# A change to a kernel

A Trainium2 kernel in Tile. Each change is traced through the code before it is run; then its result is given, and at the end why.

## The inputs

From the reference program:

~~~python
D_MODEL = 2048
BATCH = 1
SEQ = 256
DEPTH = 1
D_MIX = D_MODEL
HEAD_DIM = 128
ATT_HEADS = (D_MIX // 2) // HEAD_DIM
D_ATT = ATT_HEADS * HEAD_DIM
D_RNN = D_MIX - D_ATT
RNN_BLOCKS = 8
RNN_BLOCK = D_RNN // RNN_BLOCKS
CONV_WIDTH = 4
LRU_C = 8.0
Q_BLOCK = 128
COL_Q = 0
COL_K = COL_Q + D_ATT
COL_V = COL_K + D_ATT
COL_F = COL_V + D_ATT
COL_RX = COL_F + ATT_HEADS
COL_RG = COL_RX + D_RNN
D_IN_PROJ = COL_RG + D_RNN
N_GROUPS = 4
EXPERTS_PER_GROUP = 8
N_EXPERTS = N_GROUPS * EXPERTS_PER_GROUP
TOP_K_INNER = 2
D_EXPERT = D_MODEL // 8
D_PLE = 256
FORGET_BIAS_INIT = 2.0
EPS = 1e-6
kernel_name = "hymba_fox_rglru_hmoe_layer"
_drawn_inputs = setup_inputs
def setup_inputs(seed: int = 0) -> dict:
    key = jax.random.key(seed)
    ks = jax.random.split(key, 32)
    f32 = jnp.float32
    def nrm(k, shape, scale):
        return jax.random.normal(k, shape, f32) * scale
    def gain(k, shape):
        return 1.0 + 0.02 * jax.random.normal(k, shape, f32)
    u = jax.random.uniform(ks[12], (DEPTH, D_RNN), f32, 0.9, 0.999)
    s_lam = u ** (1.0 / LRU_C)
    lru_lambda = jnp.log(s_lam) - jnp.log1p(-s_lam)
    return {
        "x": nrm(ks[0], (BATCH, SEQ, D_MODEL), 1.0),
        "p": nrm(ks[1], (DEPTH, BATCH, SEQ, D_PLE), 1.0),
        "mix_norm": gain(ks[2], (DEPTH, D_MODEL)),
        "w_in": nrm(ks[3], (DEPTH, D_MODEL, D_IN_PROJ), D_MODEL ** -0.5),
        "b_forget": FORGET_BIAS_INIT + 0.1 * jax.random.normal(ks[4], (DEPTH, ATT_HEADS), f32),
        "q_norm": gain(ks[5], (DEPTH, HEAD_DIM)),
        "k_norm": gain(ks[6], (DEPTH, HEAD_DIM)),
        "conv_w": nrm(ks[7], (DEPTH, CONV_WIDTH, D_RNN), CONV_WIDTH ** -0.5),
        "conv_b": nrm(ks[8], (DEPTH, D_RNN), 0.02),
        "w_rec_gate": nrm(ks[9], (DEPTH, RNN_BLOCKS, RNN_BLOCK, RNN_BLOCK), RNN_BLOCK ** -0.5),
        "b_rec_gate": nrm(ks[10], (DEPTH, D_RNN), 0.02),
        "w_in_gate": nrm(ks[11], (DEPTH, RNN_BLOCKS, RNN_BLOCK, RNN_BLOCK), RNN_BLOCK ** -0.5),
        "b_in_gate": nrm(ks[13], (DEPTH, D_RNN), 0.02),
        "lru_lambda": lru_lambda,
        "w_out": nrm(ks[14], (DEPTH, D_MIX, D_MODEL), D_MIX ** -0.5),
        "ffn_norm": gain(ks[15], (DEPTH, D_MODEL)),
        "w_router_group": nrm(ks[16], (DEPTH, D_MODEL, N_GROUPS), D_MODEL ** -0.5),
        "w_router_expert": nrm(ks[17], (DEPTH, D_MODEL, N_EXPERTS), D_MODEL ** -0.5),
        "w_expert_gate": nrm(ks[18], (DEPTH, N_EXPERTS, D_MODEL, D_EXPERT), D_MODEL ** -0.5),
        "w_expert_up": nrm(ks[19], (DEPTH, N_EXPERTS, D_MODEL, D_EXPERT), D_MODEL ** -0.5),
        "w_expert_down": nrm(ks[20], (DEPTH, N_EXPERTS, D_EXPERT, D_MODEL), D_EXPERT ** -0.5),
        "ple_norm": gain(ks[21], (DEPTH, D_MODEL)),
        "w_ple_gate": nrm(ks[22], (DEPTH, D_MODEL, D_MODEL), D_MODEL ** -0.5),
        "w_ple_up": nrm(ks[23], (DEPTH, D_PLE, D_MODEL), D_PLE ** -0.5),
    }
def setup_inputs(seed=0):
    import zlib
    import numpy as np
    out = dict(_drawn_inputs(seed))
    spreads = {}
    factors = {'mix_norm': 3.762,
     'q_norm': 6.427,
     'k_norm': 6.849,
     'b_rec_gate': 8.0,
     'b_in_gate': 8.0,
     'ffn_norm': 2.916,
     'ple_norm': 8.0}
    for name, (base, spread) in spreads.items():
        noise = np.random.default_rng([zlib.crc32(name.encode()), seed]).standard_normal(out[name].shape)
        drawn = base * np.exp(spread * noise) if base else spread * noise
        out[name] = __import__('jax').numpy.asarray(drawn.astype(out[name].dtype))
    for name, factor in factors.items():
        out[name] = (out[name] * factor).astype(out[name].dtype)
    return out
~~~

## The kernel

This version passes the check below. Parts that the changes do not touch are left out, as marked.

~~~python
from collections import deque
from contextlib import ExitStack
import concourse.bass as bass
import concourse.tile as tile
from concourse import bass_utils, mybir
from concourse.bass import ds, ts
from concourse.masks import make_identity
from concourse._compat import with_exitstack
F32 = mybir.dt.float32
F32R = mybir.dt.float32r
BF16 = mybir.dt.bfloat16
I32 = mybir.dt.int32
U32 = mybir.dt.uint32
AF = mybir.ActivationFunctionType
ALU = mybir.AluOpType
AX = mybir.AxisListType
PSUM = bass.MemoryType.PSUM
P = 128
S = 256
D = 2048
KT = D // P
NH = 8
DH = 128
NE = 32
CAP = 64
# ... lines 26 to 31 left out
LIGHT = 32
HEAVY = 4
ROUNDS = tuple((128 * r, 64, (2 * r, 2 * r + 1)) for r in range(HEAVY // 2)) + tuple(
    (64 * HEAVY + 32 * (j - HEAVY), LIGHT, tuple(range(j, j + 4))) for j in range(HEAVY, NE, 4))
SLOTS = 128 * len(ROUNDS)
BLOCKS = ((0, 512), (512, 512), (1024, 512), (1536, 256), (1792, 256))
FIXED = 4
STAGE1 = tuple((CAP, (j, j + 1)) for j in range(0, FIXED + HEAVY, 2)) + tuple(
# ... lines 40 to 55 left out
def hymba_layer_kernel(ctx, tc, x, xT, gains, w_in, w_f, rnn_v, w_gates, qk_g, b_f, w_out,
# ... lines 57 to 63 left out
    tps = psum1.enter_context(tc.tile_pool(name="tps", bufs=4, space=PSUM))
    slots = deque([ring] * RING)
    def slot():
        pool = slots.popleft()
        slots.append(pool)
        return pool.tile([P, 2048], F32, tag="w", name="wchunk")
# ... lines 70 to 73 left out
    def bank(pool, tag):
        return pool.tile([P, 512], F32, tag=tag, name=tag)
# ... lines 76 to 84 left out
    order = ExitStack()
    order.enter_context(tc.manual_schedule(engines={mybir.EngineType.SP}))
# ... lines 87 to 92 left out
    wk = w1.enter_context(tc.tile_pool(name="wk", bufs=1, side="right"))
# ... lines 94 to 111 left out
    def X(kt):
# ... lines 113 to 123 left out
    for _ in range(WARM):
# ... lines 125 to 138 left out
        for tb in range(2):
            nc.sync.dma_start(h[:, tb, :], x[tb * P:(tb + 1) * P, :])
        ss = wk.tile([P, 2], F32, name="ss")
        for tb in range(2):
# ... lines 143 to 145 left out
        ps = bank(tps, "t")
        for tb in range(2):
# ... lines 148 to 158 left out
    def proj_chT(nb, mid=None):
        ps = [bank(acc, "acc") for _ in range(2)]
        for kc in range(4):
# ... lines 162 to 170 left out
            for j in range(4):
# ... lines 172 to 174 left out
                for blk in range(4):
                    o = ps[blk // 2][:, (blk % 2) * S:(blk % 2 + 1) * S]
                    cs = slice(blk * P, (blk + 1) * P)
                    first = kt == 0 and blk % 2 == 0
                    last = kt == KT - 1 and blk % 2 == 1
# ... lines 180 to 184 left out
        ps = [bank(acc, "acc") for _ in range(2)]
# ... lines 186 to 274 left out
    def forget():
# ... lines 276 to 285 left out
        ps = bank(tps, "t")
        for kt in range(KT):
# ... lines 288 to 294 left out
        ps = bank(tps, "t")
# ... lines 296 to 312 left out
        pt = bank(tps, "t")
        for tb in range(2):
# ... lines 315 to 317 left out
    def normed(ps, nm):
        ss = wk.tile([P, 2, 4], F32, tag="qss", name="qss", bufs=2)
        for tb in range(2):
# ... lines 321 to 324 left out
        sc = wk.tile([P, 2, 4], F32, tag="qsc", name="qsc", bufs=2)
# ... lines 326 to 336 left out
        for tb in range(2):
# ... lines 338 to 342 left out
        for tb in range(2):
            nc.tensor.transpose(qk[:, tb * P:(tb + 1) * P], qn[:, tb, :], ident)
        for tb in range(2):
# ... lines 346 to 392 left out
    half = []
    for g in range(2):
# ... lines 395 to 397 left out
        half.append((qn, kn, v))
# ... lines 399 to 402 left out
    def w_out_steps(nh, ps, steps):
        for st in steps:
            w = chunk(w_out[nh, st])
            for j in range(2):
                k = korder[2 * st + j]
                for n in range(2):
                    uh, ul = split_unit(w[:, (2 * j + n) * 512:(2 * j + n + 1) * 512])
                    for tb in range(2):
                        o = ps[2 * tb + n]
                        c = slice(tb * P, (tb + 1) * P)
# ... lines 413 to 416 left out
        for n in range(2):
            for tb in range(2):
                hs = h[:, tb, (2 * nh + n) * 512:(2 * nh + n + 1) * 512]
                nc.vector.tensor_tensor(hs, hs, ps[2 * tb + n], ALU.add)
    xstack.close()
# ... lines 422 to 428 stand in the diff
    dest = const2.tile([P, 2, 2, 2], F32, name="dest")
    ids = const2.tile([P, NE], I32, name="ids")
    starts = const2.tile([P, NE], I32, name="starts")
    wr = const2.tile([P, 2, 2, 2], F32, name="wr")
    scat8 = const2.tile([P, S], F32R, name="scat8")
    sort_t = tri.rearrange("p (a e) -> p a e", a=4)
    cap_t = rnnv.rearrange("p a b -> p (a b)").rearrange("p (a e) -> p a e", a=2)
    overn = const2.tile([P, 1], I32, name="overn")
    off = const2.tile([P, NE], F32, name="off")
    iota = const2.tile([P, P], F32, name="iota")
    pos01 = const2.tile([P, 2, 2], F32, name="pos01")
    ring2 = ctx.enter_context(tc.tile_pool(name="ring2", bufs=RING2, reuse_waits="tile"))
    slots.extend([ring2] * RING2)
    ps0 = [bank(acc, "acc") for _ in range(4)]
    qn, kn, v = half[1]
    for hd in range(4, 8):
        attention(hd, qn[hd - 4], kn[hd - 4], v)
    w1.close()
    r3 = ExitStack()
    ring3 = r3.enter_context(tc.tile_pool(name="ring3", bufs=RING3, reuse_waits="tile"))
    slots.extend([ring3] * RING3)
    rt = phase1.enter_context(tc.tile_pool(name="rt", bufs=1, side="right", reuse_waits="tile"))
    wrt = rt.tile([P, KT, 36], F32, name="wrt")
# ... lines 452 to 457 stand in the diff
    nc.gpsimd.memset(lower, 1.0)
    nc.gpsimd.affine_select(lower, lower, [[1, P]], ALU.is_gt, 0.0, base=0, channel_multiplier=-1)
    ones_bf = rt.tile([P, P], BF16, name="ones_bf")
    nc.gpsimd.memset(ones_bf, 1.0)
    fold = rt.tile([P, 36], F32, name="fold")
    nc.vector.tensor_tensor(fold, ident[:, 0:36], ident[:, 64:100], ALU.add)
    lgs = rt.tile([P, S], F32, name="lgs")
    nc.gpsimd.memset(lgs, 0.0)
    ss2 = rt.tile([P, 2, 4], F32, name="ss2")
    w_out_steps(0, ps0, range(8))
    w_out_evac(0, ps0)
    def router_chunk(n, lg):
        hT = rt.tile([P, 4, S], F32, tag="hT", name="hT", bufs=2)
        for a in range(2):
# ... lines 472 to 476 left out
            for b in range(2):
                kt = 4 * n + 2 * a + b
                g = gain_sb[:, 1, kt:kt + 1]
                if b == 0:
                    nc.scalar.activation(hT[:, 2 * a + b, :], ps[:, b * S:(b + 1) * S], AF.Copy, scale=g)
# ... lines 482 to 487 left out
        for tb in range(2):
            jk = rt.tile([P, 512], BF16, tag="rjk", name="rjk", bufs=2)
# ... lines 490 to 502 left out
        for tb in range(2):
# ... lines 504 to 519 left out
    hsplit = []
    def split_h(n):
        for tb in range(2):
            a = prep.tile([P, 512], F32R, tag="uh", name="hh")
            b = prep.tile([P, 512], F32R, tag="ul", name="hl")
            hs = h[:, tb, n * 512:(n + 1) * 512]
            nc.scalar.activation(a, hs, AF.Copy)
            nc.gpsimd.tensor_tensor(b, hs, a.bitcast(F32), ALU.subtract)
            hsplit.append((a, b))
# ... lines 529 to 536 left out
        ps = bank(acc, "acc")
        for _ in range(cnt):
            nc.tensor.matmul(ps[:, :P], ident, src, start=True, stop=True)
    lt = bank(tps, "t")
    for tb in range(2):
# ... lines 542 to 547 left out
    asg = const2.tile([P, 2, NE], BF16, name="asg")
    mg = const2.tile([P, 2, 8], F32, name="mg")
    me = const2.tile([P, 2, 8], F32, name="me")
    ig = rt.tile([P, 2, 8], U32, name="ig")
    ie = rt.tile([P, 2, 8], U32, name="ie")
    fi = const2.tile([P, 1], F32, name="fi")
    gm = const2.tile([P, 2, NE], F32, name="gm")
    gn = const2.tile([P, 2, NE], F32, name="gn")
    wt = const2.tile([P, 2, 8], F32, name="wt")
    ltv = lt[:, :72].rearrange("p (t e) -> p t e", t=2)
    nc.vector.tensor_copy(g8[:, :, 0:4], ltv[:, :, 0:4])
    for tb in range(2):
        nc.vector.max(mg[:, tb, :], g8[:, tb, :])
        nc.vector.max_index(ig[:, tb, :], mg[:, tb, :], g8[:, tb, :])
    grpb = grp.rearrange("p a b -> p (a b)")[:, None, :].to_broadcast([P, 2, NE])
    nc.vector.tensor_tensor(gm, grpb, ig[:, :, 0:1].to_broadcast([P, 2, NE]), ALU.not_equal)
    nc.vector.scalar_tensor_tensor(e32, gm, -NEG, ltv[:, :, 4:36], ALU.mult, ALU.add)
    for tb in range(2):
        nc.vector.max(me[:, tb, :], e32[:, tb, :])
        nc.vector.max_index(ie[:, tb, :], me[:, tb, :], e32[:, tb, :])
    nc.vector.tensor_tensor(oh, iota[:, None, None, :NE].to_broadcast([P, 2, 2, NE]),
                            ie[:, :, 0:2, None].to_broadcast([P, 2, 2, NE]), ALU.is_equal)
    nc.vector.tensor_tensor(asg, oh[:, :, 0, :], oh[:, :, 1, :], ALU.add)
    rk = bank(tps, "t")
    cn = bank(tps, "t")
    nc.tensor.matmul(rk[:, :NE], lower, asg[:, 0, :], start=True, stop=True)
    nc.tensor.matmul(rk[:, NE:2 * NE], lower, asg[:, 1, :], start=True, stop=False)
    nc.tensor.matmul(rk[:, NE:2 * NE], ones_bf, asg[:, 0, :], start=False, stop=True)
    nc.tensor.matmul(cn[:, :NE], ones_bf, asg[:, 0, :], start=True, stop=False)
    nc.tensor.matmul(cn[:, :NE], ones_bf, asg[:, 1, :], start=False, stop=True)
    keep_warm(oh.rearrange("p a b e -> p (a b e)"), 15)
    pos = rt.tile([P, 2, NE], F32, name="pos")
    fit, past = grp.rearrange("p a b -> p (a b)"), e32
    rkv = rk[:, :2 * NE].rearrange("p (t e) -> p t e", t=2)
    nc.vector.tensor_scalar(fit, cn[:, :NE], float(CAP), None, ALU.min)
    nc.vector.tensor_tensor_scan(row0, ones[:, :NE], fit, 0.0, ALU.mult, ALU.add)
    nc.vector.tensor_scalar(past, rkv, float(CAP), 4000.0, ALU.is_ge, ALU.mult)
    nc.vector.tensor_tensor(off, row0, fit, ALU.subtract)
    nc.vector.tensor_tensor(past, past, rkv, ALU.add)
    nc.vector.tensor_tensor(pos, past, off[:, None, :].to_broadcast([P, 2, NE]), ALU.add)
# ... lines 588 to 621 stand in the diff
        for tb in range(2):
            nc.vector.tensor_scalar(gm[:, tb, :], oh[:, tb, 0, :], wt[:, tb, 3:4], None, ALU.mult)
            nc.vector.scalar_tensor_tensor(gm[:, tb, :], oh[:, tb, 1, :], wt[:, tb, 4:5], gm[:, tb, :], ALU.mult, ALU.add)
# ... lines 625 to 637 stand in the diff
            nc.vector.tensor_tensor(gn, rks, cap[:, None, :].to_broadcast(two), ALU.is_ge)
            nc.vector.scalar_tensor_tensor(gn, gn, 4000.0, rks, ALU.mult, ALU.add)
            nc.vector.tensor_tensor(gn, gn, start[:, None, :].to_broadcast(two), ALU.add)
            for tb in range(2):
                nc.vector.tensor_tensor(ohd, oh[:, tb, :, :], gn[:, tb:tb + 1, :].to_broadcast(two), ALU.mult)
# ... lines 643 to 654 stand in the diff
        nc.vector.tensor_scalar(base1, ord1, float(LIGHT), float(LIGHT * (FIXED + HEAVY)), ALU.mult, ALU.min)
# ... lines 656 to 683 stand in the diff
        over = srt.tile(wide, BF16, tag="cmp", name="over")[:, 0:4, :]
        for j in range(4):
            nc.vector.tensor_scalar(over[:, j, :], free, float(CAP * j), None, ALU.is_gt)
        nc.vector.tensor_reduce(fi, over, AX.XY, ALU.add)
        nc.vector.tensor_copy(overn, fi)
    def scatter_map():
        slots.remove(ring3)
        held = ring3.tile([P, 8, S], F32R, tag="w", name="held")
        scat.extend(held[:, k, :] for k in range(8))
        scat.append(scat8)
        pt = bank(p_t, "t")
        for k in range(2):
            for tb in range(2):
                dg = mw.tile([P, P], F32, tag="q", name="dg")
                nc.vector.tensor_scalar(dg, ident, dest[:, 1, tb, k:k + 1], None, ALU.mult)
                nc.tensor.matmul(pt[:, (2 * k + tb) * P:(2 * k + tb + 1) * P], ones, dg, start=True, stop=True)
        rows = srt.tile([P, 2, S], F32, tag="cmp", name="rows")
# ... lines 701 to 707 stand in the diff
                                           ALU.is_equal, ALU.add)
    dram = ctx.enter_context(tc.tile_pool(name="dram", bufs=1, space=bass.MemoryType.DRAM))
    h1 = dram.tile([P, 2, D], F32, name="h1")
    nc.scalar.dma_start(h1, h)
    phase1.close()
    psum1.close()
    moe = ExitStack()
    mw = moe.enter_context(tc.tile_pool(name="mw", bufs=2, side="right", reuse_waits="tile"))
    gath = ExitStack()
    xsp = gath.enter_context(tc.tile_pool(name="xsp", bufs=1, side="right", reuse_waits="tile"))
    ahead, gates, gate_pools = {}, [], []
    xsT = [xsp.tile([P, 2, 512], F32, name=f"xsT{g}") for g in range(2)]
    with ExitStack() as early:
        for i, keys in enumerate(EARLY):
            pool = early.enter_context(tc.tile_pool(name=f"early{i}", bufs=len(keys), side="right", reuse_waits="tile"))
            for key in keys:
                ahead[key] = pool.tile([P, 2048], F32, tag="w", name="wchunk")
        for q in range(4):
            for e in range(FIXED):
                if (e, q) not in ahead:
                    ahead[e, q] = chunk(w_gu[e, q])
        for src in (w_pu[0], w_pu[1], w_pg[0][0], w_pg[0][1]):
            gates.append(chunk(src))
            gate_pools.append(slots.pop())
        for e, q in sum(EARLY, ()):
            nc.sync.dma_start(ahead[e, q], w_gu[e, q])
    g = 2
    for i, keys in enumerate(EARLY):
        pool = gath.enter_context(tc.tile_pool(name=f"xsp{i}", bufs=1, side="right", reuse_waits="tile"))
        xsT += [pool.tile([P, 2, 512], F32, name=f"xsT{g + k}") for k in range(2 * len(keys))]
        g += 2 * len(keys)
    srt = gath.enter_context(tc.tile_pool(name="srt", bufs=1, side="right", reuse_waits="tile"))
    p_s1, p_y, p_o, p_t = [moe.enter_context(tc.tile_pool(name=n, bufs=2, space=PSUM, reuse_waits="tile"))
                           for n in ("p_s1", "p_y", "p_o", "p_t")]
    iota256 = xsT[1][:, 1, S:]
    nc.gpsimd.iota(iota256, [[1, S]], base=0, channel_multiplier=0, allow_small_or_imprecise_dtypes=True)
    sel01 = [xsp.tile([P, 512], F32R, name=f"sel01{tb}") for tb in range(2)]
    def select(half):
        if half:
            nc.vector.tensor_scalar(pos01, pos01, -float(S), None, ALU.add)
        for tb in range(2):
# ... lines 749 to 803 stand in the diff
        nc.vector.tensor_copy(sc, pt[:, 0:2])
        return sc
    store, scat = [], []
    def hold(p):
        if p == 0:
# ... lines 809 to 837 stand in the diff
        per = 1024 // cn
        y = bank(p_y, "y")
        ws = []
        for i, j in enumerate(who):
            if i % per == 0:
                both = slot()[:, :2 * cn * min(per, len(who))].rearrange("p (i f) -> p i f", f=2 * cn)
            ex = nc.sync.value_load(sorted_id[0:1, j:j + 1], min_val=0, max_val=NE - 1)
            nc.sync.dma_start(both[:, i % per, :], w_dn[b][ds(ex, 1)].rearrange("a p f -> p (a f)"))
            ws.append(both[:, i % per, :].rearrange("p (k f) -> p k f", k=2))
        for f in range(2):
            for i, w in enumerate(ws):
                nc.tensor.matmul(y[i * width:(i + 1) * width, :cn], store[f][:, first + i * width:first + (i + 1) * width],
                                 w[:, f, :], start=f == 0, stop=f == 1)
        yh = plb.tile([P, 512], F32R, tag="yh", name="yh")[:, :cn]
        yl = plb.tile([P, 512], F32R, tag="yl", name="yl")[:, :cn]
        nc.scalar.activation(yh, y[:, :cn], AF.Copy)
        nc.vector.tensor_tensor(yl, y[:, :cn], yh.bitcast(F32), ALU.subtract)
        return r, yh, yl
    def scatter(o, p, *parts):
        for i, yy in enumerate(parts):
# ... lines 858 to 860 left out
    def ple_up(n):
        if n == 0:
            u.extend(ring2.tile([P, 2048], F32, tag="w", name="u") for _ in range(2))
            for _ in range(2):
                slots.remove(ring2)
            held_up[0] = srt.tile([P, 2 * S], F32, tag="cmp", name="pTs")
            nc.sync.dma_start(held_up[0], pT.rearrange("p a b -> p (a b)"))
        held_up[1] = gates[n // 2]
        if n % 2 == 0:
            slots.append(gate_pools[n // 2])
# ... lines 871 to 877 stand in the diff
                nc.tensor.matmul(ps, ph[:, k, cs], uh, start=k == 0, stop=False)
                nc.tensor.matmul(ps, ph[:, k, cs], ul, start=False, stop=False)
                nc.tensor.matmul(ps, pl[:, k, cs], uh, start=False, stop=k == 1)
# ... lines 881 to 946 stand in the diff
    plb = moe.enter_context(tc.tile_pool(name="plb", bufs=2, side="right", reuse_waits="tile"))
    z = plb.tile([P, 2, D], F32, name="z", bufs=1)
    ss3 = plb.tile([P, 2, len(BLOCKS)], F32, name="ss3", bufs=1)
    rstd3 = plb.tile([P, 2], F32, name="rstd3", bufs=1)
    end = len(BLOCKS) - 1
    def gate_block(b):
        c0, cn = BLOCKS[b]
        th = plb.tile([P, 4, S], F32R, tag="th", name="th")
        tl = plb.tile([P, 4, S], F32R, tag="tl", name="tl")
        for a in range(0, cn // P, 2):
            ps = bank(p_t, "t")
            pair = range(min(2, cn // P - a))
# ... lines 959 to 962 left out
            for j in pair:
                kt = c0 // P + a + j
                g = gain_sb[:, 2, kt:kt + 1]
                nc.scalar.activation(th[:, a + j, :], ps[:, j * S:(j + 1) * S], AF.Copy, scale=g)
                nc.vector.scalar_tensor_tensor(tl[:, a + j, :], ps[:, j * S:(j + 1) * S], g,
                                               th[:, a + j, :].bitcast(F32), ALU.mult, ALU.subtract)
        for tb in range(2):
            jk = plb.tile([P, 512], BF16, tag="jk", name="jk", bufs=1)
            nc.scalar.activation(jk[:, :cn], h[:, tb, c0:c0 + cn], AF.Square, accum_out=ss3[:, tb, b:b + 1])
        if b == end:
            nc.vector.tensor_reduce(rstd3, ss3, AX.X, ALU.add)
            rsqrt_mean(rstd3, rstd3, 2, D)
        return th, tl
    def gate_chunk(b, n):
        kn = BLOCKS[b][1] // P * 512
        if b == 0 and n < 2:
            slots.append(gate_pools[2 + n])
# ... lines 980 to 982 left out
        if n % 2 == 0:
            two[:] = [slot()]
# ... lines 985 to 987 left out
    def gate_step(b, n, th, tl, w, pre=()):
# ... lines 989 to 992 left out
        pool, tag = (p_s1, "s1") if n % 2 == 0 else (p_t, "t")
        parts = [(tb, 0, 512, bank(pool, tag)) for tb in range(2)]
        if final:
            parts[1:] = [(1, 0, 256, parts[1][3]), (1, 256, 256, bank(p_y, "y"))]
        for j, (tb, c0, cn, ps) in ([(j, q) for q in parts for j in range(kn)] if final else
                                    [(j, q) for j in range(kn) for q in parts]):
            if not final and tb == 0:
                uh, ul = pre[j] if j < len(pre) else split_unit(w[:, j * 512:(j + 1) * 512])
            elif final:
                uh, ul = units[j]
            cs = slice(tb * P, (tb + 1) * P)
            o, a, c = ps[:, :cn], uh[:, c0:c0 + cn], ul[:, c0:c0 + cn]
# ... lines 1005 to 1007 left out
        for tb, c0, cn, ps in parts:
            cs = slice(n * 512 + c0, n * 512 + c0 + cn)
            zz = z[:, tb, cs]
            if b == 0:
                nc.scalar.activation(zz, ps[:, :cn], AF.Copy)
            else:
                nc.vector.tensor_tensor(zz, zz, ps[:, :cn], ALU.add)
            if b == end:
                eng = nc.vector if final or (n == 2) else nc.gpsimd
                nc.scalar.activation(zz, zz, AF.Sigmoid, scale=rstd3[:, tb:tb + 1])
# ... lines 1018 to 1025 stand in the diff
        o = [bank(p_o, "o") for _ in range(2)]
        for r in range(1, len(ROUNDS)):
            step = b > 0 and r % 2 == 0
            if step:
                w = gate_chunk(b - 1, r // 2 - 1)
                pre = [split_unit(w[:, j * 512:(j + 1) * 512]) for j in range(min(2, w.shape[1] // 512))]
            nxt = down(r, b)
            scatter(o, *ready)
# ... lines 1034 to 1041 stand in the diff
            nc.vector.tensor_tensor(hs, hs, o[tb][:, :cn], ALU.add)
        if b < end:
            ready = down(0, b + 1)
        t = gate_block(b)
    ws = [gate_chunk(end, n) for n in range(4)]
    for n in range(4):
        gate_step(end, n, *t, ws[n])
    moe.close()
    r3.close()
    while ring3 in slots:
        slots.remove(ring3)
    def overflow():
        st = ExitStack()
        p_s1, p_y, p_o, p_t = [st.enter_context(tc.tile_pool(name=n, bufs=2, space=PSUM, reuse_waits="tile"))
                               for n in ("q_s1", "q_y", "q_o", "q_t")]
        mw = st.enter_context(tc.tile_pool(name="ov", bufs=2, side="right", reuse_waits="tile"))
# ... lines 1058 to 1060 left out
        caps = cap_t[:, 0, :]
        for k, pat in enumerate(([[0, 4], [1, NE]], [[CAP, 4], [0, NE]])):
            nc.gpsimd.iota(vals[:, k, :], pat, base=0, channel_multiplier=0, allow_small_or_imprecise_dtypes=True)
        first = vals[:, 1, :].rearrange("p (a e) -> p a e", a=4)
        nc.vector.tensor_tensor(first, first, caps[:, None, :].to_broadcast([P, 4, NE]), ALU.add)
        inc = mw.tile([P, 4, 128], F32, tag="q", name="inc")
        overf = inc[:, 3, :]
        for j in range(4):
            nc.vector.tensor_scalar(overf[:, j * NE:(j + 1) * NE], cap_t[:, 1, :], float(CAP * j), None, ALU.is_gt)
        nc.vector.tensor_tensor_scan(inc[:, 0, :], ones[:, :128], overf, 0.0, ALU.mult, ALU.add)
        lst = mw.tile([P, 2, 16], F32, tag="lst", name="lst", bufs=1)
        lsti = mw.tile([P, 2, 16], I32, tag="lsti", name="lsti", bufs=1)
        nc.vector.memset(lst, 0.0)
        for b in range(14):
            nc.vector.scalar_tensor_tensor(inc[:, 1, :], inc[:, 0, :], float(b + 1), overf, ALU.is_equal, ALU.mult)
# ... lines 1076 to 1079 left out
        with tc.For_i(0, nov, 1) as i:
# ... lines 1081 to 1093 left out
            xs = mw.tile([P, KT, CAP], F32, tag="oxs", name="oxs", bufs=1)
            for kt in range(KT):
                pt = bank(p_t, "t")
# ... lines 1097 to 1099 left out
            pt = bank(p_t, "t")
            for tb in range(2):
                nc.tensor.matmul(pt[:CAP, 0:2], q[:, tb, :], rc[:, 4 + 2 * tb:6 + 2 * tb], start=tb == 0, stop=tb == 1)
            sc = mw.tile([P, 3], F32, tag="sc", name="osc")
            nc.vector.tensor_copy(sc[:CAP, 0:2], pt[:CAP, 0:2])
            nc.vector.tensor_tensor(sc[:CAP, 2:3], sc[:CAP, 0:1], sc[:CAP, 1:2], ALU.mult)
            pt = bank(p_t, "t")
# ... lines 1107 to 1110 left out
            s1 = bank(p_s1, "s1")
# ... lines 1112 to 1118 left out
            sg = mw.tile([P, 256], F32, tag="sg", name="osg")
            nc.scalar.activation(sg[:CAP, :], s1[:CAP, 0:256], AF.Silu, scale=sc[:CAP, 1:2])
            hid = mw.tile([P, 256], F32, tag="hid", name="ohid")
            nc.vector.scalar_tensor_tensor(hid[:CAP, :], s1[:CAP, 256:512], sc[:CAP, 2:3], sg[:CAP, :], ALU.mult, ALU.mult)
            pt = bank(p_t, "t")
# ... lines 1124 to 1145 left out
    def ple_phase():
        st = ExitStack()
        ple = st.enter_context(tc.tile_pool(name="ple", bufs=1, side="right", reuse_waits="tile"))
        p_a = st.enter_context(tc.tile_pool(name="p_a", bufs=4, space=PSUM, reuse_waits="tile"))
        p_b = st.enter_context(tc.tile_pool(name="p_b", bufs=4, space=PSUM, reuse_waits="tile"))
# ... lines 1151 to 1173 left out
        for n in range(4):
# ... lines 1175 to 1186 left out
            for tb in range(2):
                cs = slice(n * 512, (n + 1) * 512)
                sg = ple.tile([P, 512], F32, tag="psg", name="psg", bufs=2)
# ... lines 1190 to 1242 left out
def kernel(**inputs):
# ... lines 1244 to 1248 left out
    args = [
        nc.dram_tensor(k, a.shape, mybir.dt.from_np(a.dtype), kind="ExternalInput").ap()
        for k, a in arrays.items()
    ]
    args.append(nc.dram_tensor("out", (S, D), F32, kind="ExternalOutput").ap())
# ... lines 1254 to 1257 left out
~~~

## The check

Each version is built for the chip and then run in the instruction-level simulator with its race detector on. The run must end, and the outputs must be finite and agree with the reference within bounds. A version can fail by a data race, a semaphore race, a deadlock, NaN or inf, wrong values, a read of memory that it has not written, or a refusal by the build. The simulator fills memory that was never written with NaN and refuses most reads of bytes that still belong to an earlier tile. Tile gives a tile its slot at its first write; tiles of one tag take their slots in the order in which the code first writes them, while other ready work may be reordered; a deadlock over slots is found when the kernel is built.

## Change 1, to the kernel above

~~~diff
--- before.py
+++ after.py
@@ -422,7 +422,8 @@
     const2 = ctx.enter_context(tc.tile_pool(name="const2", bufs=1, reuse_waits="tile"))
     rank_bc = const2.tile([P, 2, NE], F32, name="rank_bc")
     row0 = const2.tile([P, NE], F32, name="row0")
-    offi = const2.tile([P, NE], I32, name="offi")
+    offi = const2.tile([P, FIXED], I32, name="offi")
+    ku = const2.tile([P, NE], F32, name="ku")
     place = const2.tile([P, 3, NE], I32, name="place")
     sorted_id = const2.tile([P, NE], I32, name="sorted_id")
     slot_id = const2.tile([P, len(ROUNDS)], F32, name="slot_id")
@@ -452,6 +453,7 @@
     nc.scalar.dma_start(wrt, w_rt)
     nc.gpsimd.iota(iota, [[1, P]], base=0, channel_multiplier=0, allow_small_or_imprecise_dtypes=True)
     nc.gpsimd.iota(slot_id, [[P, len(ROUNDS)]], base=0, channel_multiplier=1, allow_small_or_imprecise_dtypes=True)
+    nc.gpsimd.iota(ku, [[512, NE]], base=0, channel_multiplier=0, allow_small_or_imprecise_dtypes=True)
     grp = rt.tile([P, 4, 8], F32, name="grp")
     nc.gpsimd.iota(grp, [[1, 4], [0, 8]], base=0, channel_multiplier=0, allow_small_or_imprecise_dtypes=True)
     lower = rt.tile([P, P], BF16, name="lower")
@@ -588,34 +590,67 @@
     pj = rt.tile([P, 2, 2, NE], F32, name="pj")
     nc.vector.tensor_tensor(pj, oh, pos[:, :, None, :].to_broadcast([P, 2, 2, NE]), ALU.mult)
     nc.vector.tensor_reduce(pos01, pj, AX.X, ALU.add)
-    nc.vector.tensor_copy(offi, off)
+    nc.vector.tensor_copy(offi, off[:, 0:FIXED])
     skey = const2.tile([P, 3, NE], F32, name="skey")
-    top = rt.tile([P, 2, 8], F32, name="top")
-    tid = rt.tile([P, 4, 8], U32, name="tid")
-    nc.vector.scalar_tensor_tensor(skey[:, 0, :], cn[:, :NE], float(NE), iota[:, :NE], ALU.mult, ALU.add)
-    nc.vector.tensor_copy(skey[:, 1, :], skey[:, 0, :])
-    nc.vector.memset(skey[:, 1, 0:FIXED], -1.0)
-    left = skey[:, 1, :]
-    for k in range(4):
-        nc.vector.max(top[:, k % 2, :], left)
-        nc.vector.max_index(tid[:, k, :], top[:, k % 2, :], skey[:, 1, :])
-        if k < 3:
-            nc.vector.scalar_tensor_tensor(skey[:, 2, :], left, top[:, k % 2, 7:8], left, ALU.is_lt, ALU.mult)
-            left = skey[:, 2, :]
-    nc.vector.tensor_copy(ids, tid.rearrange("p a b -> p (a b)"))
     rks = const2.tile([P, 2, NE], F32, name="rks")
     cns = const2.tile([P, NE], F32, name="cns")
     nc.scalar.activation(rks, rk[:, :2 * NE].rearrange("p (t e) -> p t e", t=2), AF.Copy)
     nc.scalar.activation(cns, cn[:, :NE], AF.Copy)
-    def late_routing():
-        nc.vector.tensor_scalar(gn, asg, -1000.0, 1000.0, ALU.mult, ALU.add)
-        nc.vector.tensor_tensor(rank_bc, gn, rks, ALU.add)
+    def by_rank():
+        nc.vector.scalar_tensor_tensor(skey[:, 0, :], cns, 16384.0, ku, ALU.mult, ALU.add)
+        nc.vector.tensor_scalar(skey[:, 1, :], off, 511.0, None, ALU.min)
+        nc.vector.tensor_tensor(skey[:, 0, :], skey[:, 0, :], skey[:, 1, :], ALU.add)
+        nc.vector.tensor_copy(skey[:, 1, FIXED:], skey[:, 0, FIXED:])
+        nc.vector.memset(skey[:, 1, 0:FIXED], -1.0)
+        top = skey[:, 2, :]
+        for k in range(4):
+            v = top[:, 8 * k:8 * k + 8]
+            nc.vector.max(v, skey[:, 1, :])
+            if k < 3:
+                nc.vector.scalar_tensor_tensor(skey[:, 1, :], skey[:, 1, :], v[:, 7:8], skey[:, 1, :], ALU.is_lt, ALU.mult)
+        nc.vector.tensor_copy(ku[:, 0:FIXED], skey[:, 0, 0:FIXED])
+        nc.vector.tensor_copy(ku[:, FIXED:], top[:, 0:NE - FIXED])
+        nc.vector.tensor_copy(starts, ku)
+        nc.vector.tensor_scalar(ids, starts, 9, 31, ALU.logical_shift_right, ALU.bitwise_and)
+    def by_rank_rest():
+        nc.vector.tensor_scalar(starts, starts, 511, None, ALU.bitwise_and)
+        order_, base, heavy, shift = (sort_t[:, k, :] for k in range(4))
+        row, free = cap_t[:, 0, :], cap_t[:, 1, :]
+        nc.vector.tensor_copy(row, starts)
+        wide = FIXED + HEAVY
+        for a, b, m in ((0, wide, 512 - CAP), (wide, NE, 512 - LIGHT)):
+            nc.vector.tensor_scalar(base[:, a:b], row[:, a:b], float(m), None, ALU.min)
+        nc.vector.tensor_copy(starts, base)
+        nc.vector.tensor_tensor(row, row, base, ALU.subtract)
+        nc.vector.tensor_scalar(shift, row, float(CAP - LIGHT), None, ALU.min)
+        cmp = srt.tile([P, 2, NE * FIXED], F32, tag="cmp", name="few")
+        a = cmp[:, 0, :].rearrange("p (u s) -> p u s", s=FIXED)
+        b = cmp[:, 1, :].rearrange("p (s u) -> p s u", s=FIXED)
+        nc.vector.tensor_tensor(a, ku[:, None, 0:FIXED].to_broadcast([P, NE, FIXED]),
+                                ku[:, :, None].to_broadcast([P, NE, FIXED]), ALU.is_gt)
+        nc.vector.tensor_reduce(order_, a, AX.X, ALU.add)
+        nc.vector.tensor_tensor(order_[:, FIXED:], order_[:, FIXED:], iota[:, 0:NE - FIXED], ALU.add)
+        nc.vector.tensor_tensor(b, ku[:, None, :].to_broadcast([P, FIXED, NE]),
+                                ku[:, 0:FIXED, None].to_broadcast([P, FIXED, NE]), ALU.is_gt)
+        nc.vector.tensor_reduce(order_[:, 0:FIXED], b, AX.X, ALU.add)
+        nc.vector.tensor_scalar(heavy, order_, float(HEAVY), None, ALU.is_lt)
+        nc.vector.tensor_scalar(base, order_, float(LIGHT), float(LIGHT * HEAVY), ALU.mult, ALU.min)
+        nc.vector.scalar_tensor_tensor(base, order_, float(LIGHT), base, ALU.mult, ALU.add)
+        nc.vector.tensor_scalar(free, heavy, -1.0, 1.0, ALU.mult, ALU.add)
+        nc.vector.tensor_tensor(place[:, 0, :], shift, free, ALU.mult)
+        nc.vector.tensor_copy(place[:, 1, :], base)
+        nc.vector.scalar_tensor_tensor(free, base, float(LIGHT - SLOTS), heavy, ALU.add, ALU.mult)
+        nc.vector.tensor_scalar(place[:, 2, :], free, float(SLOTS), None, ALU.add)
+    def token_weights():
         nc.vector.tensor_tensor(wt[:, :, 0:1], me[:, :, 1:2], me[:, :, 0:1], ALU.subtract)
         nc.vector.tensor_tensor(g8[:, :, 0:4], g8[:, :, 0:4], mg[:, :, 0:1].to_broadcast([P, 2, 4]), ALU.subtract)
         for tb in range(2):
             r = rstd2[:, tb:tb + 1]
             nc.scalar.activation(wt[:, tb, 1:2], wt[:, tb, 0:1], AF.Exp, scale=r)
             nc.scalar.activation(g8[:, tb, 4:8], g8[:, tb, 0:4], AF.Exp, scale=r, accum_out=wt[:, tb, 2:3])
+        nc.vector.tensor_scalar(gn, asg, -1000.0, 1000.0, ALU.mult, ALU.add)
+        nc.vector.tensor_tensor(rank_bc, gn, rks, ALU.add)
+    def token_weights_rest():
         nc.vector.scalar_tensor_tensor(wt[:, :, 3:4], wt[:, :, 1:2], 1.0, wt[:, :, 2:3], ALU.add, ALU.mult)
         nc.vector.reciprocal(wt[:, :, 3:4], wt[:, :, 3:4])
         nc.vector.tensor_tensor(wt[:, :, 4:5], wt[:, :, 3:4], wt[:, :, 1:2], ALU.mult)
@@ -625,13 +660,12 @@
             for k in range(2):
                 nc.vector.tensor_scalar(wr[:, tb, k, 0:1], wt[:, tb, 3 + k:4 + k], rstd2[:, tb:tb + 1], None, ALU.mult)
                 nc.vector.tensor_copy(wr[:, tb, k, 1:2], rstd2[:, tb:tb + 1])
-        by_count()
     def by_count():
         order_, base, heavy, shift = (sort_t[:, k, :] for k in range(4))
         cap_, free = cap_t[:, 0, :], cap_t[:, 1, :]
         wide, two = [P, NE, NE], [P, 2, NE]
         ranks, k0 = iota[:, :NE], skey[:, 0, :]
-        cmp = srt.tile(wide, BF16, name="cmp")
+        cmp = srt.tile(wide, BF16, tag="cmp", name="cmp")
         ohd = srt.tile([P, 2, NE], F32, name="ohd")
         ord1, base1, cap1 = skey[:, 1, :], skey[:, 2, :], asg[:, 0, :]
         def dests(n, cap, start):
@@ -643,12 +677,12 @@
                 nc.vector.tensor_reduce(dest[:, n, tb, :], ohd, AX.X, ALU.add)
         nc.vector.tensor_tensor(cmp, k0[:, None, :].to_broadcast(wide), k0[:, :, None].to_broadcast(wide), ALU.is_gt)
         nc.vector.tensor_reduce(ord1, cmp[:, :, FIXED:], AX.X, ALU.add)
+        yield
         nc.vector.tensor_scalar(ord1, ord1, float(FIXED), None, ALU.add)
         nc.vector.tensor_copy(ord1[:, 0:FIXED], ranks[:, 0:FIXED])
         nc.vector.tensor_scalar(cap1, ord1, float(FIXED + HEAVY), float(CAP - LIGHT), ALU.is_lt, ALU.mult)
         nc.vector.tensor_scalar(free, cap1, -1.0, float(512 - LIGHT), ALU.mult, ALU.add)
         nc.vector.tensor_tensor(row0, off, free, ALU.min)
-        nc.vector.tensor_copy(starts, row0)
         nc.vector.tensor_tensor(row0, off, row0, ALU.subtract)
         nc.vector.tensor_tensor(shift, row0, cap1, ALU.min)
         nc.vector.tensor_scalar(cap1, cap1, float(LIGHT), None, ALU.add)
@@ -656,28 +690,23 @@
         nc.vector.scalar_tensor_tensor(base1, ord1, float(LIGHT), base1, ALU.mult, ALU.add)
         nc.vector.tensor_tensor(base1, base1, row0, ALU.add)
         dests(0, cap1, base1)
+        yield
         nc.vector.tensor_reduce(order_, cmp, AX.X, ALU.add)
         nc.vector.tensor_scalar(heavy, order_, float(HEAVY), None, ALU.is_lt)
         nc.vector.tensor_scalar(cap_, heavy, float(CAP - LIGHT), float(LIGHT), ALU.mult, ALU.add)
         nc.vector.tensor_scalar(base, order_, float(LIGHT), float(LIGHT * HEAVY), ALU.mult, ALU.min)
         nc.vector.scalar_tensor_tensor(base, order_, float(LIGHT), base, ALU.mult, ALU.add)
+        yield
         nc.vector.tensor_scalar(free, heavy, -1.0, 1.0, ALU.mult, ALU.add)
         nc.vector.tensor_tensor(shift, shift, free, ALU.mult)
-        nc.vector.tensor_copy(place[:, 0, :], shift)
-        nc.vector.tensor_copy(place[:, 1, :], base)
-        nc.vector.scalar_tensor_tensor(free, base, float(LIGHT - SLOTS), heavy, ALU.add, ALU.mult)
-        nc.vector.tensor_scalar(place[:, 2, :], free, float(SLOTS), None, ALU.add)
         nc.vector.tensor_tensor(base, base, row0, ALU.add)
         nc.vector.tensor_tensor(base, base, shift, ALU.subtract)
         dests(1, cap_, base)
-    def by_count_rest():
-        order_ = sort_t[:, 0, :]
-        cap_, free = cap_t[:, 0, :], cap_t[:, 1, :]
-        wide = [P, NE, NE]
-        ranks = iota[:, :NE]
-        cmp = srt.tile(wide, BF16, name="cmp")
+        yield
+        cmp = srt.tile(wide, BF16, tag="cmp", name="cmp")
         nc.vector.tensor_tensor(cmp, ranks[:, :, None].to_broadcast(wide), order_[:, None, :].to_broadcast(wide), ALU.is_equal)
         nc.vector.tensor_tensor(cmp, cmp, ranks[:, None, :].to_broadcast(wide), ALU.mult)
+        yield
         nc.vector.tensor_reduce(free, cmp, AX.X, ALU.add)
         nc.vector.tensor_copy(sorted_id, free)
         nc.vector.tensor_tensor(free, cns, cap_, ALU.subtract)
@@ -701,7 +730,7 @@
         nc.vector.tensor_copy(rows.rearrange("p a b -> p (a b)"), pt)
         yield
         for r in range(len(ROUNDS)):
-            if r % 2 == 0 and r:
+            if r:
                 yield
             nc.vector.tensor_scalar(scat[r], rows[:, 0, :], slot_id[:, r:r + 1], None, ALU.is_equal)
             nc.vector.scalar_tensor_tensor(scat[r], rows[:, 1, :], slot_id[:, r:r + 1], scat[r].bitcast(F32),
@@ -749,55 +778,70 @@
             sl = sel01[tb][:, half * S:(half + 1) * S]
             nc.vector.tensor_scalar(sl, iota256, pos01[:, tb, 0:1], None, ALU.is_equal)
             nc.vector.scalar_tensor_tensor(sl, iota256, pos01[:, tb, 1:2], sl.bitcast(F32), ALU.is_equal, ALU.add)
-    with tc.high_priority():
-        select(0)
-    def gather(g, half):
-        if g % 2 == 0 and (g > 2 or half):
-            if g == 0:
-                hsplit.clear()
-            split_h(g // 2)
+    select(0)
+    def split_for(i):
+        if i % 2 == 1 and i < 13:
+            split_h((i + 3) // 2 % 4)
+    def gather(i):
+        half, g = divmod(i, 8)
         ps = bank(p_t, "t") if g % 2 == 0 else bank(p_o, "o")
         cols = slice(half * S, (half + 1) * S)
         for j in range(2):
-            kt = 2 * g + j
-            c = slice((kt % 4) * P, (kt % 4 + 1) * P)
+            c = slice(((2 * g + j) % 4) * P, ((2 * g + j) % 4 + 1) * P)
             for tb in range(2):
-                a, b = hsplit[2 * (g // 2) + tb]
+                a, b = hsplit[2 * (i // 2) + tb]
                 nc.tensor.matmul(ps[:, j * S:(j + 1) * S], a[:, c], sel01[tb][:, cols], start=tb == 0, stop=False)
                 nc.tensor.matmul(ps[:, j * S:(j + 1) * S], b[:, c], sel01[tb][:, cols], start=False, stop=tb == 1)
+        split_for(i)
+        return ps
+    def evacuate(i, ps):
+        half, g = divmod(i, 8)
+        cols = slice(half * S, (half + 1) * S)
         for j in range(2):
             gn_ = gain_sb[:, 1, 2 * g + j:2 * g + j + 1]
             if j == 0:
                 nc.scalar.activation(xsT[g][:, j, cols], ps[:, j * S:(j + 1) * S], AF.Copy, scale=gn_)
             else:
                 nc.vector.tensor_scalar(xsT[g][:, j, cols], ps[:, j * S:(j + 1) * S], gn_, None, ALU.mult)
-    def offsets(r, after=None):
+    def engine_of(r):
+        return nc.scalar if r in (1, 3) else nc.vector
+    def offsets(r):
         width, who = STAGE1[r]
+        eng = engine_of(r)
         if r < FIXED // 2:
-            return [nc.vector.value_load(offi[0:1, e:e + 1], min_val=0, max_val=CAP * (FIXED - 1)) for e in who]
-        with tc.issue_after(after.ins):
-            es = [nc.vector.value_load(ids[0:1, j - FIXED:j - FIXED + 1], min_val=0, max_val=NE - 1) for j in who]
-            return [nc.vector.value_load(starts[0:1, ds(e, 1)], min_val=0, max_val=512 - width) for e in es]
-    def stage1(r, g, offs, ws, s1):
+            return [eng.value_load(offi[0:1, u:u + 1], min_val=0, max_val=CAP * (FIXED - 1)) for u in who]
+        return [eng.value_load(starts[0:1, u:u + 1], min_val=0, max_val=512 - width) for u in who]
+    def copies(r, g, offs):
         width = STAGE1[r][0]
         xs = xsp.tile([P, 2, P], F32, tag="xs", name="xs", bufs=3)
         for i, o in enumerate(offs):
-            made = nc.vector.tensor_copy(xs[:, :, i * width:(i + 1) * width], xsT[g][:, :, ds(o, width)])
+            to, src = xs[:, :, i * width:(i + 1) * width], xsT[g][:, :, ds(o, width)]
+            if engine_of(r) is nc.scalar:
+                nc.scalar.activation(to, src, AF.Copy)
+            else:
+                nc.vector.tensor_copy(to, src)
+        return xs
+    def stage1(r, g, xs, ws, s1):
+        width = STAGE1[r][0]
         for j in range(2):
             kt = 2 * g + j
             for i, w in enumerate(ws):
                 k = (kt % 4) * 512
                 nc.tensor.matmul(s1[i * width:(i + 1) * width, :], xs[:, j, i * width:(i + 1) * width], w[:, k:k + 512],
                                  start=kt == 0, stop=kt == KT - 1)
-        return made
-    def slot_scalars(r):
-        pt = bank(p_t, "t")
+    def slot_masks(r):
+        masks = []
         for tb in range(2):
             q = mw.tile([P, 2, P], F32, tag="q", name="q")
             d = mw.tile([P, 2], F32, tag="d", name="d")
             nc.gpsimd.tensor_scalar(d, dest[:, 0, tb, :], float(-P * r), None, ALU.add)
             for k in range(2):
                 nc.gpsimd.tensor_scalar(q[:, k, :], iota, d[:, k:k + 1], None, ALU.is_equal)
+            masks.append(q)
+        return masks
+    def slot_scalars(masks):
+        pt = bank(p_t, "t")
+        for tb, q in enumerate(masks):
             for k in range(2):
                 nc.tensor.matmul(pt[:, 0:2], q[:, k, :], wr[:, tb, k, :], start=tb + k == 0, stop=tb + k == 2)
         sc = mw.tile([P, 2], F32, tag="sc", name="sc")
@@ -809,29 +853,30 @@
             for f in range(2):
                 slots.remove(ring3)
                 store.append(ring3.tile([P, 2048], F32, tag="w", name="store")[:, :SLOTS + LIGHT])
-    def hidden(r, s1, sc):
+    def finish(r, masks):
         width, who = STAGE1[r]
+        s1 = banks.pop(r)
+        sc = slot_scalars(masks)
         sg = mw.tile([P, 256], F32, tag="sg", name="sg")
         nc.scalar.activation(sg, s1[:, 0:256], AF.Silu, scale=sc[:, 1:2])
+        yield
         hid = mw.tile([P, 256], F32, tag="hid", name="hid")
-        made = nc.vector.scalar_tensor_tensor(hid, s1[:, 256:512], sc[:, 0:1], sg, ALU.mult, ALU.mult)
+        nc.vector.scalar_tensor_tensor(hid, s1[:, 256:512], sc[:, 0:1], sg, ALU.mult, ALU.mult)
         pt = bank(p_t, "t")
         for f in range(2):
             nc.tensor.transpose(pt[:, f * P:(f + 1) * P], hid[:, f * P:(f + 1) * P], ident)
-        for i, e in enumerate(who):
-            with tc.issue_after(made.ins):
-                at = slice(e, e + 1)
-                if r >= FIXED // 2:
-                    at = ds(nc.vector.value_load(ids[0:1, e - FIXED:e - FIXED + 1], min_val=0, max_val=NE - 1), 1)
-                at = [nc.vector.value_load(place[0:1, k, at], min_val=0, max_val=m)
-                      for k, m in enumerate((LIGHT, SLOTS - LIGHT, SLOTS)) if width == CAP or k == 1]
+        yield
+        for i, u in enumerate(who):
+            at = [nc.scalar.value_load(place[0:1, k, u:u + 1], min_val=0, max_val=m)
+                  for k, m in enumerate((LIGHT, SLOTS - LIGHT, SLOTS)) if width == CAP or k == 1]
             for f in range(2):
                 part = pt[:, f * P + i * width:f * P + (i + 1) * width]
                 if width == CAP:
-                    nc.vector.tensor_copy(store[f][:, ds(at[1], LIGHT)], part[:, ds(at[0], LIGHT)])
-                    nc.vector.tensor_copy(store[f][:, ds(at[2], LIGHT)], part[:, LIGHT:])
+                    nc.scalar.activation(store[f][:, ds(at[1], LIGHT)], part[:, ds(at[0], LIGHT)], AF.Copy)
+                    nc.scalar.activation(store[f][:, ds(at[2], LIGHT)], part[:, LIGHT:], AF.Copy)
                 else:
-                    nc.vector.tensor_copy(store[f][:, ds(at[0], LIGHT)], part)
+                    nc.scalar.activation(store[f][:, ds(at[0], LIGHT)], part, AF.Copy)
+            yield
     def down(r, b):
         c0, cn = BLOCKS[b]
         first, width, who = ROUNDS[r]
@@ -871,7 +916,7 @@
         ph, pl = [t.rearrange("p (a b) -> p a b", a=2) for t in split_unit(held_up[0])]
         units = [split_unit(held_up[1][:, (2 * (n % 2) + k) * 512:(2 * (n % 2) + k + 1) * 512]) for k in range(2)]
         for tb in range(2):
-            ps = bank(p_s1, "s1")
+            ps = bank(p_o, "o")
             cs = slice(tb * P, (tb + 1) * P)
             for k in range(2):
                 uh, ul = units[k]
@@ -881,66 +926,94 @@
             nc.scalar.activation(u[tb][:, n * 512:(n + 1) * 512], ps, AF.Copy)
     def s1_bank(r):
         return bank(p_y, "y") if r in (2, 3) else bank(p_s1, "s1")
-    def finish_round(r):
-        hold(r)
-        hidden(r, banks.pop(r), slot_scalars(r))
+    order.close()
+    order.enter_context(tc.manual_schedule(engines={
+        mybir.EngineType.SP, mybir.EngineType.PE, mybir.EngineType.DVE, mybir.EngineType.Activation}))
     pairs = FIXED // 2
-    banks = {r: s1_bank(r) for r in range(pairs)}
-    offs = [offsets(r) for r in range(pairs)]
-    for g in range(8):
-        gather(g, 0)
-        for r in range(pairs):
-            made = stage1(r, g, offs[r], [ahead[e, g // 2] for e in STAGE1[r][1]], banks[r])
-        if g == 1:
-            anchor = made
-    with tc.issue_after(anchor.ins):
-        late_routing()
-        select(1)
-    behind = deque(range(pairs))
+    last = len(STAGE1) - 1
+    banks, offs, who, ws, todo = {}, {}, {}, {}, deque()
+    def experts(r):
+        return [nc.sync.value_load(ids[0:1, u:u + 1], min_val=0, max_val=NE - 1) for u in STAGE1[r][1]]
+    def fetch(r, q):
+        if r < pairs:
+            return [ahead[e, q] for e in STAGE1[r][1]]
+        if q == 0:
+            who[r] = experts(r)
+        got = []
+        for e in who[r]:
+            got.append(slot())
+            nc.sync.dma_start(got[-1], w_gu[ds(e, 1), q].rearrange("a p f -> p (a f)"))
+        return got
+    def step():
+        while todo and next(todo[0], todo) is todo:
+            todo.popleft()
+    hold(0)
+    counts = by_count()
+    for r in range(pairs):
+        offs[r] = offsets(r)
+        banks[r] = s1_bank(r)
+    ps = gather(0)
+    evacuate(0, ps)
+    for i in range(16):
+        g = i % 8
+        first = pairs * (i // 8)
+        if i == 8:
+            for r in range(pairs, 2 * pairs):
+                banks[r] = s1_bank(r)
+        nxt = gather(i + 1) if i < 15 else None
+        xs = [copies(r, g, offs[r]) for r in range(first, first + pairs)]
+        if i < 15:
+            evacuate(i + 1, nxt)
+        for r in range(first, first + pairs):
+            if g % 2 == 0:
+                ws[r] = fetch(r, g // 2)
+            stage1(r, g, xs[r - first], ws[r], banks[r])
+        if i == 0:
+            by_rank()
+        elif i == 1:
+            by_rank_rest()
+        elif i == 2:
+            token_weights()
+        elif i == 3:
+            token_weights_rest()
+        elif i < 8:
+            next(counts, None)
+        if i == 6:
+            select(1)
+            for r in range(pairs, 2 * pairs):
+                offs[r] = offsets(r)
+            masks = slot_masks(0)
+        if i == 7:
+            todo.append(finish(0, masks))
+        if i == 11:
+            todo.append(finish(1, slot_masks(1)))
+        if i in (14, 15):
+            next(counts, None)
+        if i >= 8:
+            step()
+    offs[2 * pairs] = offsets(2 * pairs)
     parts = scatter_map()
-    def experts(r):
-        return [nc.sync.value_load(ids[0:1, j - FIXED:j - FIXED + 1], min_val=0, max_val=NE - 1) for j in STAGE1[r][1]]
-    def fetch(who, q):
-        ws = []
-        for e in who:
-            ws.append(slot())
-            nc.sync.dma_start(ws[-1], w_gu[ds(e, 1), q].rearrange("a p f -> p (a f)"))
-        return ws
-    both = range(pairs, pairs + HEAVY // 2)
-    offs, who, ws = {}, {}, {}
-    for r in both:
+    for r in range(2 * pairs, last + 1):
         banks[r] = s1_bank(r)
-        offs[r], who[r] = offsets(r, made), experts(r)
-    for g in range(8):
-        gather(g, 1)
-        for r in both:
-            if g % 2 == 0:
-                ws[r] = fetch(who[r], g // 2)
-            made = stage1(r, g, offs[r], ws[r], banks[r])
-        if g == 1:
-            with tc.issue_after(made.ins):
-                by_count_rest()
-        if g % 4 == 3:
-            finish_round(behind.popleft())
-    behind.extend(both)
-    last = len(STAGE1) - 1
-    for r in range(both[-1] + 1, last + 1):
-        banks[r] = s1_bank(r)
-        offs, who = offsets(r, made), experts(r)
+        if r > 2 * pairs:
+            todo.append(finish(r - 1, masks))
         for g in range(8):
             if g % 2 == 0:
-                ws = fetch(who, g // 2)
-            made = stage1(r, g, offs, ws, banks[r])
-            if g == 1 and r < last:
-                with tc.issue_after(made.ins):
-                    next(parts, None)
-            if g % 4 == 3 and behind:
-                finish_round(behind.popleft())
-        behind.append(r)
-        if r == last - 1:
-            finish_round(behind.popleft())
-            for n in range(4):
-                ple_up(n)
+                ws[r] = fetch(r, g // 2)
+            xs = copies(r, g, offs[r])
+            stage1(r, g, xs, ws[r], banks[r])
+            if r == 2 * pairs and g in (0, 4):
+                todo.append(finish(r - 2 + g // 4, slot_masks(r - 2 + g // 4)))
+            step()
+            if r > 2 * pairs and g in (3, 5):
+                next(parts, None)
+            if r == last - 1 and g % 2 == 0:
+                ple_up(g // 2)
+            if r < last and g == 6:
+                offs[r + 1] = offsets(r + 1)
+        masks = slot_masks(r)
+    order.close()
+    order.enter_context(tc.manual_schedule(engines={mybir.EngineType.SP, mybir.EngineType.PE}))
     for _ in parts:
         pass
     gath.close()
@@ -1018,8 +1091,6 @@
                 eng.tensor_tensor(zz, zz, u[tb][:, cs], ALU.mult)
                 eng.tensor_tensor(zz, zz, h[:, tb, cs], ALU.add)
                 nc.sync.dma_start(out[tb * P:(tb + 1) * P, cs], zz)
-    order.close()
-    order.enter_context(tc.manual_schedule(engines={mybir.EngineType.SP, mybir.EngineType.PE}))
     t, two = None, []
     ready = down(0, 0)
     for b, (c0, cn) in enumerate(BLOCKS):
@@ -1034,8 +1105,9 @@
             ready = nxt
             if step:
                 gate_step(b - 1, r // 2 - 1, *t, w, pre)
-            if behind and r == 4:
-                finish_round(behind.popleft())
+            if b == 0 and r == 2:
+                for _ in finish(last, masks):
+                    pass
         scatter(o, *ready)
         for tb in range(2):
             hs = h[:, tb, c0:c0 + cn]
~~~

### Trace

1. Hunks in the diff's order.
   - const2: `offi` shrinks to 4 columns, and `ku` [P, 32] F32 is new.
   - An iota writes 512·u into `ku`.
   - Routing: `top` and `tid` go. `by_rank`, `by_rank_rest`, `token_weights` and `token_weights_rest` come, over `skey`, `starts`, `ids`, `sort_t`, `cap_t`, `place` and tag "cmp" in `srt`.
   - `by_count` becomes a generator, absorbs `by_count_rest`, and stops writing `starts` and `place`.
   - `scatter_map` now yields before every r ≥ 1.
   - `gather` is split from `evacuate`. Copies for rounds 1 and 3 move to ACT. `slot_masks` is separated from `slot_scalars`.
   - `finish` is a generator, and its store copies run on ACT.
   - `ple_up` takes its banks from `p_o`.
   - The main loops are rewritten with manual order on SP, PE, DVE and ACT, and return to SP and PE after `masks = slot_masks(r)`.
   - `finish(last, masks)` runs in block 0 at r == 2.

2. Keys: `cns*16384 + 512u + min(off,511)`. The largest is 256·16384 + 15872 + 511 = 4210687, below 2^24, so fp32 holds it exactly. Bits 9 to 13 hold u and bits 0 to 8 hold the offset. Is `off` = 512 lost? It is a prefix sum of at most 512 assignments, so an expert starting at 512 has no tokens. Keys are distinct, and a tie in count puts the higher u first, as in the old key.

3. Extraction: after each `max`, values not below `v[:, 7:8]` become 0 and the fixed ones stay -1. Live keys are at least 4·512 = 2048, so zeros never outrank them. Passes give 8+8+8+4 = 28 keys, and `top[:, 0:28]` is what is copied to `ku`. The temporary in `skey[:,1,:]` is consumed before it is overwritten. Integer shift and AND on I32 are exact in the raw-bit mode that the Trainium skill's page on DVE scalar operands describes. Closed.

4. Places: `order_` for u ≥ 4 is (fixed keys greater) + (u-4). For u < 4 it is the count of all greater keys, so it is the full rank. Base peaks at 31·32 + 128 = 1120 = SLOTS - LIGHT, with SLOTS = 9·128 = 1152. The clamp is 448 for u < 8 and 480 above, which matches `free` in `by_count`. `place` and `starts` are now indexed by rank, and both `offsets` and `finish` index by u. Closed.

5. `by_count` resumptions: i = 4, 5, 6, 7, 14, 15, six calls for five yields and the end. `dests(0,...)` runs at i = 5 and `slot_masks(0)` at i = 6. `asg` is read at i = 2 and overwritten at i = 5. `wr` is filled at i = 3, before `slot_scalars` at i = 8. "cmp" tiles here are sequential: `few` at i = 1, `cmp` at i = 4 (last read at i = 6), the second `cmp` at i = 14, `over` at i = 15. All ends are met in order.

6. `finish` steps: finish(0) runs at i = 8 to 11 and finish(1) at i = 12 to 15. finish(2) takes r = 4, g = 0 to 3, finish(3) takes g = 4 to 7, and finish(4) takes r = 5, g = 0 to 5. Are there bank waits? Bank 4 in `p_s1` needs bank 0, whose last read is at i = 9. Bank 6 needs bank 4, whose last read is at r = 5, g = 1. The two "q" slots of one mask set are read before the next set is written. No cycle here.

7. Store: `hold(0)` takes two entries out of `slots` early, but the tiles are first written at i = 10. Ring fetches before that point in code need only slots of tiles already read. Block 0 runs `finish(last)` after `down(2, 0)`. The last four ranks sit at order 24 or later, in rounds 7 and 8. Nothing reads them early.

8. `scatter_map`: there are 4 CAP rounds, and the 24 remaining experts at four per LIGHT round give 6 more, so `last` = 9. The tail of STAGE1 is left out, but LIGHT = 32 on 128 partitions admits only four per round, as in ROUNDS. Calls come at `r > 2 * pairs and g in (3, 5)`, two per round for r = 5..9. Call 1 (r = 5, g = 3) writes `rows = srt.tile([P, 2, S], F32, tag="cmp", name="rows")`. Call 2 makes scat[0]. By the end of r = 7 six calls have made scat[0..4]. scat[5], [6] come at r = 8, g = 3, 5, and scat[7], [8] at r = 9, g = 3, 5.
   Each reads `rows[:, 0, :]` and `rows[:, 1, :]`, so `rows` stays live until r = 9, g = 5.

9. `ple_up`: `if r == last - 1 and g % 2 == 0: ple_up(g // 2)` first runs at r = 8, g = 0. With n == 0 it executes `held_up[0] = srt.tile([P, 2 * S], F32, tag="cmp", name="pTs")` and `nc.sync.dma_start(held_up[0], ...)`. `srt` is opened with `bufs=1`, and neither tile overrides it. Can `held_up[0]` have its own slot? No: same pool, same tag, one slot, and `rows` still has four pairs of readers ahead in code. The DMA therefore waits for DVE's scat[8] at r = 9, g = 5.

10. Can that read go ahead of the DMA? The earlier version also had scat[8] left when it called `ple_up`, but its manual order named only SP there, so DVE could take that read first. Now the order covers SP, PE, DVE and Activation until after the r loop. On SP the DMA stands before the fetches of r = 8, q = 1, 2, 3 and of all r = 9. On PE the ple_up(0) matmuls need `ph`, split from `held_up[0]`, and stand before the stage1 matmuls of r = 8, g = 1. DVE must pass `copies` for r = 8, g = 1..7 and r = 9, g = 0..5 before scat[8]. Those write `xs` tiles with `bufs=3`, freed only by stage1 matmuls that PE cannot reach. The cycle closes: held_up DMA → scat[8] → `xs` copies → stage1 matmuls → ple_up matmuls (also the SP fetches) → held_up DMA. It does not depend on which engine `split_unit` uses.

11. Remaining places. `ple_up` on `p_o`: gather is finished with those banks after `gather(15)`, called at i = 14, and the `o` tiles of the block loop come later, so they are free. The "q" tiles `dg` fall between mask sets. ACT copies from PSUM to SBUF are legal. No other fault was found.

12. Weighing: steps 2 to 7 close, and the one fault is the single "cmp" slot asked for at r = 8 while `rows` has readers up to r = 9, under an order that fixes all four engines. It holds on every schedule and would be met while the slots are assigned at build, before any value could be wrong. The forecast is a deadlock.

Verdict before the run: it deadlocks (chance of passing: 4 in 100).

### Result

The version deadlocked.

~~~text
DeadlockException: Deadlock detected!
Tile pTs_6290 (needed by I-6291, InstDMACopy from kernel.py::912) is waiting for a slot of tag 'cmp' of pool 'srt' (bufs=1); all of that tag's slots are held by rows_5519.
Tile q_6853 (needed by I-6856, InstTensorScalarPtr from kernel.py::839) is waiting for a slot of tag 'q' (without tag= or offset=, a tile's tag is its name) of pool 'mw' (bufs=2); all of that tag's slots are held by q_6608, q_6613.
If the tiles on a line above must be live at the same time, raise bufs= for their tag or give some of them another tag.
  line 1326, in kernel: with tile.TileContext(nc) as tc:
~~~

## Trying a fix

Steps 9 and 10 found this: `pTs_6290` wants the one 'cmp' slot of 'srt' while `rows_5519` is held. `q_6853`, waiting on `q_6608` and `q_6613`, is a consequence behind the stalled PE. A repair must place all ten `parts` calls before `ple_up(0)`; another tag would cost space.

~~~diff
--- before.py
+++ after.py
@@ -1006,5 +1006,5 @@
                 todo.append(finish(r - 2 + g // 4, slot_masks(r - 2 + g // 4)))
             step()
-            if r > 2 * pairs and g in (3, 5):
+            if r > 2 * pairs and g % 2 == 1:
                 next(parts, None)
             if r == last - 1 and g % 2 == 0:
~~~

Four calls in each of r = 5, 6 and 7 make twelve. The tenth, at r = 7, g = 3, writes scat[8], so `rows` is free before r = 8. The first call moves to r = 5, g = 1, after `finish(4)` read its masks; one `p_t` bank remains for it. `held` is first written at g = 3, after that round's fetched chunks are read. No space is added. A fault hidden behind the deadlock, in values or in a left-out line, remains the risk. Chance of passing: 77 in 100.

The patched version passed the check.

The pass confirms that making `scat[8]` before `ple_up(0)` frees the "cmp" slot, and that no second fault lay behind the deadlock in the check; the patched version was not run on a chip. The patch cures the fault: the readers of `rows` now precede `pTs` in code. It gives up spreading the `scat` steps over rounds 5 to 9. The plan's "must" is too strong: a tag of its own for `pTs` would also end the wait, if `srt` has room.

## Why change 1 failed

The rule that decides the case comes from the code and the message: a tag with one slot hands it on only after the last reader of the tile that holds it, so under manual order that reader may not stand behind work that waits for the next tile of the tag. Before the change DVE was outside the manual order, which left the last `scat` step free to run first.

The build stops while ordering instructions, so no program exists.

The trace in hindsight. Steps 8 to 10 decided it, and they hold: ten calls in rounds 5 to 9 leave four `scat` steps at round 8. The message settles step 10's question whether the remaining reads of `rows` could go ahead of the DMA. Step 6 spoke of the "q" tiles; the second line of the message is a consequence of the stalled PE, not another fault. Step 8 inferred the tail of STAGE1 from LIGHT, and step 10 left the body of `split_unit` open; neither changes the finding. The pass of the patched version supports the clean closings of steps 2 to 7.

To carry over. When a change puts more engines under manual order or spreads a generator over loop trips, count the trip of its last read of each `bufs=1` tile. Compare that with the trip at which another tile of the same tag is first written.
